# A change to a kernel

A Trainium2 kernel in raw Bass. Each change is traced through the code before it is run; then its result is given, and at the end why.

## The inputs

From the reference program:

~~~python
D_MODEL = 1024
BATCH = 1
SEQ = 256
DEPTH = 2
PLE_DIM = 256
DIFF_HEADS = 8
DIFF_HEAD_DIM = 64
DIFF_V_DIM = 2 * DIFF_HEAD_DIM
MLA_HEADS = 8
MLA_Q_RANK = 384
MLA_KV_RANK = 256
MLA_NOPE_DIM = 64
MLA_ROPE_DIM = 32
MLA_V_DIM = 64
ROPE_THETA = 10000.0
REL_BUCKETS = 32
REL_MAX_DIST = 128
DENSE_FF = 2816
N_EXPERTS = 8
TOP_K = 2
EXPERT_FF = 3584
EXPERT_BLOCK = 128
Q_BLOCK = 128
EPS = 1e-5
DEEPNORM_ALPHA = (2.0 * DEPTH) ** 0.25
DEEPNORM_BETA = (8.0 * DEPTH) ** -0.25
N_DENSE = (DEPTH + 1) // 2
N_MOE = DEPTH // 2
DIFF_Q_COLS = DIFF_HEADS * 2 * DIFF_HEAD_DIM
DIFF_K_COLS = DIFF_HEADS * 2 * DIFF_HEAD_DIM
DIFF_V_COLS = DIFF_HEADS * DIFF_V_DIM
GATE_COLS = 2 * D_MODEL
IN_SIZES = (DIFF_Q_COLS, DIFF_K_COLS, DIFF_V_COLS, MLA_Q_RANK, MLA_KV_RANK, MLA_ROPE_DIM, GATE_COLS)
IN_SPLIT_IDX = [sum(IN_SIZES[:j + 1]) for j in range(len(IN_SIZES) - 1)]
IN_COLS = sum(IN_SIZES)
GRID_W = 64
EPS_2 = 1e-6
A_HEADS = 8
A_KV_HEADS = 2
A_HEAD_DIM = 64
A_BLOCK = 128
def setup_inputs(seed=0):
    out = dict(first_inputs(seed))
    for name, value in second_inputs(seed + 1).items():
        if name != "x":
            out[name + "_2"] = value
    return out
def setup_inputs(seed=0):
    import zlib
    import numpy as np
    out = dict(_drawn_inputs(seed))
    spreads = {}
    factors = {'b_gate': 4.847,
     'diff_subln_g': 3.43,
     'mla_q_norm_g': 4.995,
     'mla_kv_norm_g': 7.088,
     'q_norm_g_2': 8.0,
     'k_norm_g_2': 8.0}
    for name, (base, spread) in spreads.items():
        noise = np.random.default_rng([zlib.crc32(name.encode()), seed]).standard_normal(out[name].shape)
        drawn = base * np.exp(spread * noise) if base else spread * noise
        out[name] = jnp.asarray(drawn.astype(out[name].dtype))
    for name, factor in factors.items():
        out[name] = (out[name] * factor).astype(out[name].dtype)
    return out
~~~

## The kernel

This version passes the check below. Parts that the changes do not touch are left out, as marked.

~~~python
import math
from contextlib import ExitStack
from dataclasses import dataclass
import concourse.bass as bass
from concourse import mybir
from concourse.alu_op_type import AluOpType as ALU
F32 = mybir.dt.float32
F32R = mybir.dt.float32r
I32 = mybir.dt.int32
I16 = mybir.dt.int16
ACT = mybir.ActivationFunctionType
AX = mybir.AxisListType
# ... lines 13 to 18 left out
SLOTS = 96
# ... lines 20 to 42 left out
class Counts:
    def __init__(self, new):
        self.new, self.sems, self.n, self.known, self.found = new, {}, {}, None, {}
    def up(self, name, *keys, by=1):
        if name not in self.sems:
            self.sems[name] = self.new(name)
        self.n[name] = self.n.get(name, 0) + by
        for key in keys:
            self.found[key] = (self.sems[name], self.n[name])
        return self.sems[name], by
    def at(self, *key):
        if self.known is None:
            return None, 0
        return self.known[key]
# ... lines 57 to 236 left out
        self.units, self.unit, self.end, self.whole, self.before = [], {}, [], [], []
# ... lines 238 to 365 left out
        for ex in range(8):
# ... lines 367 to 429 left out
            o += [("t0",) + k for k in K]
            for k in range(1, 6):
                scan = step == 1 and k < 3
                o += [("lq", k) + c for c in K]
                if scan:
                    o += [("s1", l, 0, k - 1)]
                if k in (3, 4):
                    o += [("kd",) + K[k - 3]]
                if k == 5:
                    o += [("dr",) + c for c in K]
                o += [("lu", k) + c for c in K]
                if scan:
                    o += [("s2", l, 0, k - 1)]
                if step == 1 and k == 3:
                    o += [("zn", l)]
            o += fill[1:2] + [("zsig", l)] if step == 0 else []
            o += [("du", l, step)]
            if step == 0:
                o += [("M0", l, 1, d) for d in range(2)]
        for n in range(2):
            o += [("s1", l, 1, n), ("s2", l, 1, n)]
        o += [("dend", l), fill[2], ("odT", l)] + fill[3:]
    def ffn2(self, l):
        a, m, o = self.a, self.m, self.order
        o += [("rms", f"f2{l}"), ("fstart", l)]
        xt = [("xT", f"f2{l}", 1)]
        for cb in range(6):
            for k in range(2):
                o += self.gemm(("up", l, cb, k), "ffn2", m.xT, a["w_up_2"][l], "b", 8, 2816 * k + 512 * cb,
                               min(512, 2816 - 512 * cb), xt)
        self.gemms["up", l, 0, 0].fresh = f"f2{l}"
        need = [("hT2", l, c) for c in range(6)]
        dn = [self.gemm(("dn", l, cb), "ffn2", m.hT2, a["w_down_2"][l], "a", 22, 512 * cb, 512, need) for cb in range(2)]
        o += dn[0][0:1] + [("fend", l)] + dn[0][1:2] + [("flast", l)] + dn[0][2:] + dn[1]
        if l == 1:
            o += [("out", "out")]
class Engine:
    def __init__(self, k, e):
        self.e, self.p, self.m, self.a, self.c = e, k.plan, k.m, k.a, k.counts
        self.at = k.counts.at
        self.prev, self.next_unit, self.tiles = None, 0, 2
        self.last_held = self.p.last
    def up(self, name, *keys):
        sem, by = self.c.up(name, *keys)
        self.prev = (sem, self.c.n[name])
        return sem, by
    def first_inverse(self, K):
        _, step, d = K
        return self.m.A[d][d] if step else self.m.kd[d]
    def spread(self, t, d):
        return self.m.R[d][:, 4:8, :].rearrange("p a b -> p (a b)") if t else self.m.kd[d]
    def psum(self, *key):
        return self.m.ps[self.p.slot[key]]
    def run(self):
        order, j = self.p.order, 0
        while j < len(order):
            if order[j][0] == "begin":
                n = j
                while order[n][0] != "finish":
                    n += 1
                self.experts(j + 1, n)
                j = n
            else:
                self.step(j)
            j += 1
    def step(self, j):
        self.j = j
        n = min(self.p.end[j] + AHEAD, len(self.p.units))
        if j <= self.last_held:
            n = min(n, self.p.next_block)
        self.ahead(n)
        self.do(self.p.order[j])
    def more(self):
        self.ahead(min(self.p.end[self.j] + 1 + AHEAD, len(self.p.units)))
    def ahead(self, n):
        while self.next_unit < n:
            self.weights(self.next_unit)
            self.next_unit += 1
    def weights(self, u):
        pass
# ... lines 510 to 516 stand in the diff
        self.restore(state)
        self.c.n = n
        with self.e.Else():
            self.tiles = 1
            for j in range(j0, j1):
                self.step(j)
    def state(self):
        return self.prev, self.next_unit
    def restore(self, state):
        self.prev, self.next_unit = state
class Tensor(Engine):
    def __init__(self, k, e):
        super().__init__(k, e)
        self.n, self.open, self.free, self.opened = 0, set(), [(), (), (), ()], None
        self.used = [0, 0, 0, 0]
    def state(self):
        return super().state(), self.n, set(self.open), list(self.free), list(self.used)
    def restore(self, state):
        super().restore(state[0])
        self.n, self.open, self.free, self.used = state[1], set(state[2]), list(state[3]), list(state[4])
# ... lines 537 to 543 stand in the diff
        few, self.prev = self.prev, None
        least = {k: v for k, v in self.c.n.items()}
        self.restore(state)
        self.c.n = n
        with self.e.Else():
            self.tiles = 2
            for j in range(j0, j1):
                self.step(j)
        self.prev = few
        self.c.n.update(least)
    def fill(self, key, *free):
        s = min((s for s in range(4) if s not in self.open), key=lambda s: self.used[s])
        self.touch(s)
        for f in self.free[s]:
            self.e.wait_ge(*self.at(*f))
        self.free[s] = free
        self.p.slot[key] = s
        return self.m.ps[s]
    def touch(self, s):
        self.n += 1
        self.used[s] = self.n
    def close(self, *key):
        s = self.p.slot[key]
        self.open.discard(s)
        self.touch(s)
    def do(self, step):
        what, a = step[0], step[1:]
        if what == "u":
            self.unit(*a)
        elif what == "embed":
            self.e.wait_ge(*self.at("ld", "ident"))
            for t in range(2):
                self.normed("x0", t)
        elif what == "tables":
            ps = self.fill(("step",), ("dt",))
            self.e.wait_ge(*self.at("ld", "tb"))
            self.e.wait_ge(*self.at("ld", "step"))
            self.e.matmul(ps[:, 0:8], self.m.step[:, :], self.m.tb[:, :], start=True, stop=True) \
                .then_inc(*self.up("mm_table", ("full", "step")))
        elif what == "far":
            self.distances(*a)
        elif what == "bias":
            self.bias(*a)
        elif what == "cT":
            self.e.wait_ge(*self.at("lnorm", a[0], 1))
            self.turned("mla", self.m.cq, ("cqT", a[0]), 0, 3)
            self.turned("mla", self.m.ck, ("ckT", a[0]), 0, 2)
        elif what == "qTm":
            self.e.wait_ge(*self.at("rope", a[0]))
            q4 = self.m.qr[:, :, :].rearrange("p t (h n) -> p t h n", h=8)
            for nm, src in (("q", q4), ("k", self.m.kk)):
                for h0 in (0, 4):
                    self.heads("mla", src, ("hT" + nm, a[0], h0), h0, 4, 96)
        elif what == "ms":
            self.mla_scores(*a)
        elif what == "mt":
            self.turn_scores("mla", self.m.sm_, ("mt",) + a, ("mexp",) + a, a[1] % 2, 3)
        elif what == "mp":
            self.mla_values(*a)
        elif what == "dstart":
            self.e.wait_ge(*self.at("ob", a[0], 3))
            self.turned("diff", self.m.ob, ("obT", a[0]), 0, 4)
        elif what == "ds":
            self.diff_scores(*a)
        elif what == "dt":
            self.diff_turn(*a)
        elif what == "dp":
            self.diff_values(*a)
        elif what == "oaT":
            self.e.wait_ge(*self.at("dnorm", a[0]))
            self.turned("merge", self.m.oa, ("oaT",) + a, a[1], 4)
        elif what == "mT":
            self.e.wait_ge(*self.at("m", *a))
            self.turned("merge", self.m.m, ("mT",) + a, 4 * a[1], 4)
        elif what == "ln" or what == "rms":
            for t in range(1 if a[0] in self.p.split else 2):
                self.normed(a[0], t)
        elif what == "second":
            self.normed(a[0], 1)
        elif what == "pT":
# ... lines 624 to 694 left out
    def unit(self, g, j):
# ... lines 696 to 740 left out
        else:
            tiles = range(2)
            if early:
# ... lines 744 to 753 left out
                tiles = ()
            for t in tiles:
# ... lines 756 to 906 left out
    def counts(self):
        self.e.wait_ge(*self.at("cnt"))
        self.most = self.e.value_load(self.m.cnt[0:1, 0:1], min_val=0, max_val=256)
# ... lines 910 to 920 left out
    def whole(self, g, j):
        e, m, G, u = self.e, self.m, self.p.gemms[g], self.p.unit[g, j]
        ex, pair, last = g[1], g[0] == "e13", j == len(G.units) - 1
# ... lines 924 to 934 left out
        if self.tiles == 1:
# ... lines 936 to 990 left out
    def lift(self, ex):
# ... lines 992 to 994 left out
        n = SLOTS if self.tiles == 1 else 128
# ... lines 996 to 999 left out
    def upper(self, ex):
        e, m = self.e, self.m
        ps = self.fill(("xu", ex))
        if self.tiles == 1:
# ... lines 1004 to 1024 left out
    def across(self, ex, cb):
# ... lines 1026 to 1028 left out
        if self.tiles == 1:
# ... lines 1030 to 1037 left out
    def scatter(self, q):
# ... lines 1039 to 1048 left out
        for c in range(2):
            out = ps[:, 512 * c:512 * c + 512]
            if self.tiles == 2:
# ... lines 1052 to 1297 left out
class Scalar(Engine):
# ... lines 1299 to 1318 left out
    def do(self, step):
# ... lines 1320 to 1389 left out
        elif what == "counts":
            e.wait_ge(*self.at("cnt"))
            self.most = e.value_load(m.cnt[0:1, 0:1], min_val=0, max_val=256)
        elif what == "lift":
            e.wait_ge(*self.at("full", "xe", a[0], 0))
            n = SLOTS if self.tiles == 1 else 128
            e.activation(m.xe[:, 0:4, 0:n], bands(self.psum("xe", a[0]), 8)[:, 0:4, 0:n], ACT.Copy) \
                .then_inc(*self.up("a_moe", ("xe", a[0], 0)))
        elif what == "upper" and self.tiles == 2:
# ... lines 1399 to 1407 left out
        elif what == "across":
            ex, cb = a
            e.wait_ge(*self.at("full", "ac", ex, cb))
            if self.tiles == 1:
# ... lines 1412 to 1460 left out
            e.wait_ge(*self.at("full", "odT", *a))
            for y, b, q in MIXED:
                e.activation(blocks_of(m.obT3[0])[:, :, q], mixed(self.psum("odT", *a))[:, :, y, b], ACT.Copy) \
                    .then_inc(*self.up("hi_merge2", ("hiT", "odT", y) + a))
        elif what == "mdT":
            self.high("merge2", ("mdT",) + a, bands(self.psum("mdT", *a), 4), m.mT2[0][:, 4 * a[1]:4 * a[1] + 4, :])
        elif what == "fend":
            self.convolved(a[0], 5, 0)
        elif what == "flast":
            self.convolved(a[0], 5, 1)
    def gate_of_expert(self, g, ps):
        e, m, ex, cb = self.e, self.m, g[1], g[2]
        if cb > 1:
            e.wait_ge(*self.at("full", "ac", ex, cb - 2))
        elif ex:
            e.wait_ge(*self.at("full", "ac", ex - 1, 6 - cb))
        if self.tiles == 1:
            e.wait_ge(*self.at("full", *g))
            e.activation(m.hb[:, cb % 2, 0, 0:384].rearrange("p (i n) -> p i n", i=3),
                         ps[:, 0:768].rearrange("p (i c n) -> p i c n", i=3, c=2)[:, :, 0, :], ACT.Silu) \
                .then_inc(*self.up("a_moe", ("hbs", ex, cb)))
            return
        e.wait_ge(*self.at("full", "low", *g))
        e.activation(m.hb[:, cb % 2, 0, :], ps[:, 0:512], ACT.Silu).then_inc(*self.c.up("a_low", ("hbslow", ex, cb)))
        e.wait_ge(*self.at("full", *g))
        e.activation(m.hb[:, cb % 2, 1, :], ps[:, 0:512], ACT.Silu).then_inc(*self.up("a_moe", ("hbs", ex, cb)))
    def product(self, g, G):
        e, m, nm = self.e, self.m, g[0]
        if nm in ("bo", "bd", "wo", "w2", "w3", "oat", "od", "wo2", "dn"):
            if nm == "w3":
                cb, n = g[1], G.w // 128
                e.wait_ge(*self.at("ev", "w3", cb))
                e.activation(m.hT[0][:, 4 * cb:4 * cb + n, :],
                             m.tmp[:, 0:2 * G.w].rearrange("p (k n) -> p k n", n=256), ACT.Copy) \
                    .then_inc(*self.up("hi_ffn", ("hiT", "hT", cb)))
            return
        ps = self.psum(*g)
        if nm == "g":
            return
        if nm == "e13":
            self.gate_of_expert(g, ps)
            return
        e.wait_ge(*self.at("full", *g))
        if nm in ("q", "k"):
            dst = m.qT if nm == "q" else m.kT
            e.activation(dst[:, 4 * g[2]:4 * g[2] + 4, :], bands(ps, 4), ACT.Copy).then_inc(*self.up("a_qkv", ("ev",) + g))
        elif nm == "v":
            e.activation(m.v[:, :, 512 * g[2]:512 * g[2] + 512], bands(ps), ACT.Copy) \
                .then_inc(*self.up("a_qkv", ("ev",) + g))
        elif nm in ("cq", "ck"):
            dst = m.cq if nm == "cq" else m.ck
            e.activation(dst[:, :, :], bands(ps)[:, :, 0:G.w], ACT.Copy).then_inc(*self.up("a_latent", ("ev",) + g))
        elif nm == "uq":
            e.activation(m.qr[:, :, G.n0:G.n0 + G.w], bands(ps)[:, :, 0:G.w], ACT.Copy) \
                .then_inc(*self.up("a_latent", ("ev",) + g))
        elif nm == "ukv":
            cb = g[2]
            for t in range(2):
                pv = ps[:, t * 512:t * 512 + 512].rearrange("p (h n) -> p h n", h=4)
                e.activation(m.kk[:, t, 4 * cb:4 * cb + 4, 0:64], pv[:, :, 0:64], ACT.Copy)
                ins = e.activation(m.vm[:, t, 4 * cb:4 * cb + 4, :], pv[:, :, 64:128], ACT.Copy)
            ins.then_inc(*self.up("a_latent", ("ev",) + g))
        elif nm == "w1":
            if g[1]:
                e.wait_ge(*self.at("ev", "w3", g[1] - 1))
            e.activation(m.sgm[:, 0:2 * G.w], ps[:, 0:2 * G.w], ACT.Sigmoid).then_inc(*self.up("a_ffn", ("sgm", g[1])))
        elif nm == "pp":
            gP = m.gP if g[1] == 0 else m.gP1
            e.activation(gP[:, :, g[2], :], bands(ps), ACT.Copy).then_inc(*self.up("a_ple", ("ev",) + g))
        elif nm == "pg":
            if g[2]:
                e.wait_ge(*self.at("py", g[1], 0))
            e.activation(m.gE[:, :, :], bands(ps), ACT.Sigmoid).then_inc(*self.up("a_ple", ("ev",) + g))
        elif nm == "pr":
            c, o = g[1], 8 if g[1] == 0 else 0
            if c == 0:
                e.activation(m.lgt[:, :, :], bands(ps)[:, :, 0:8], ACT.Copy).then_inc(*self.up("a_route", ("logits",)))
            else:
                e.wait_ge(*self.at("py", 1, c - 1))
            e.activation(m.gE1[:, :, o:THIRD], bands(ps)[:, :, o:THIRD], ACT.Sigmoid).then_inc(*self.up("a_ple", ("ev",) + g))
# ... lines 1541 to 1547 stand in the diff
                ins = e.activation(m.yb[:, 0, 0:768], ps[:, 0:768], ACT.Copy)
            else:
                ins = e.activation(m.yb[:, 0, :], ps[:, :], ACT.Copy)
                if ex < 7:
                    ins = e.activation(m.yb[:, 1, :], self.psum("e2u", ex)[:, :], ACT.Copy)
            ins.then_inc(*self.up("a_moe", ("ev",) + g))
            if ex < 7:
                rows = self.a["yd"][256 * ex:256 * ex + 256, :]
                e.wait_ge(*self.prev)
                e.wait_ge(*self.at("ld", "blank", ex))
                if self.tiles == 1:
                    e.dma_start(rows[0:96, 0:768], m.yb[0:96, 0, 0:768]).then_inc(*self.c.up("stored", by=16))
                    e.dma_start(rows[0:96, 768:1024].rearrange("(i p) n -> p i n", p=32),
                                m.yb[96:128, 0, 0:768].rearrange("p (i n) -> p i n", i=3)) \
                        .then_inc(*self.c.up("stored", ("stored", ex), by=16))
                else:
                    for t in range(2):
# ... lines 1565 to 1571 stand in the diff
            e.activation(m.cin[g[2] % 2][:, :, 2:258], bands(ps, 4), ACT.Copy).then_inc(*self.up("a_conv", ("ev",) + g))
        elif nm == "zb":
            zr, k = m.odn[:, :, :, :].rearrange("p t h n -> p t (h n)"), g[2]
            if k == 0:
                e.activation(m.bd[:, :, :], bands(ps)[:, :, 0:32], ACT.Copy).then_inc(*self.up("a_beta", ("bdv", g[1])))
            to, of = (slice(240, 512), slice(0, 272)) if k else (slice(0, 240), slice(32, 272))
            for r, t, y in ROWS:
                ins = e.activation(zr[r, y, to], bands(ps)[r, t, of], ACT.Copy)
            ins.then_inc(*self.up("a_conv", ("ev",) + g))
        elif nm == "gm":
            e.activation(m.gm[:, (g[2] + 2) % 4], bands(ps), ACT.Sigmoid).then_inc(*self.up("a_gate2", ("ev",) + g))
        elif nm == "qa":
            e.activation(m.qk[:, :, 0:8, :], ps[:, :].rearrange("p (t h n) -> p t h n", t=2, n=64), ACT.Copy) \
                .then_inc(*self.up("a_grid", ("ev",) + g))
        elif nm == "ka":
            pv = ps[:, :].rearrange("p (t h n) -> p t h n", t=2, n=64)
            e.activation(m.qk[:, :, 8:10, :], pv[:, :, 0:2, :], ACT.Copy)
            e.activation(m.va[:, :, :, :], pv[:, :, 2:4, :], ACT.Copy).then_inc(*self.up("a_grid", ("ev",) + g))
        elif nm == "up":
            _, l, cb, k = g
            n = G.w // 128
            if (cb, k) == (0, 0):
                e.wait_ge(*self.at("ld", "cwf", l))
                e.wait_ge(*self.at("fzero", l))
            if cb:
                self.convolved(l, cb - 1, k)
                e.wait_ge(*self.at("ftap", l, cb - 1, k))
            e.activation(m.ci[k][:, 0:n, 1:257], ps[:, 0:2 * G.w].rearrange("p (c n) -> p c n", c=n), ACT.Copy) \
                .then_inc(*self.up("a_ffn2", ("ev",) + g))
            e.wait_ge(*self.prev)
            if cb > 1:
                e.wait_ge(*(self.at("hT2", l, cb - 2) if k else self.at("fm", l, cb - 2)))
            for c in range(n):
                wc = m.cwf[:, 22 * k + 4 * cb + c, 0:1]
                ins = e.activation(m.co[cb % 2][k][:, c, :], m.ci[k][:, c, 0:256], ACT.Copy, scale=wc)
            ins.then_inc(*self.up("a_ffn2", ("tap0", l, cb, k)))
    def convolved(self, l, cb, k):
        e, m, co = self.e, self.m, self.m.co[cb % 2]
        n = min(512, 2816 - 512 * cb) // 128
        if k == 0:
            e.wait_ge(*self.at("ftap", l, cb, 0))
            if cb:
                e.wait_ge(*self.at("fm", l, cb - 1))
            e.activation(m.sgf[:, 0:n, :], co[0][:, 0:n, :], ACT.Sigmoid).then_inc(*self.up("a_ffn2", ("fsg", l, cb)))
        else:
            e.wait_ge(*self.at("fm", l, cb))
            e.activation(m.hT2[0][:, 4 * cb:4 * cb + n, :], co[1][:, 0:n, :], ACT.Copy) \
                .then_inc(*self.up("hi_ffn2", ("hiT", "hT2", l, cb)))
    def beta(self, l, k):
        e, m = self.e, self.m
        if k == 0:
            e.wait_ge(*self.at("ld", "al1", l))
            e.wait_ge(*self.at("ld", "al0", l))
            e.activation(m.al[:, 0, :], m.al[:, 0, :], ACT.Exp)
            e.wait_ge(*self.at("sp0", l))
            e.activation(m.sp[:, :, :], m.sp[:, :, :], ACT.Exp).then_inc(*self.up("a_beta", ("sp1", l)))
        elif k == 1:
            e.wait_ge(*self.at("sp2", l))
            e.activation(m.sp[:, :, :], m.sp[:, :, :], ACT.Ln).then_inc(*self.up("a_beta", ("sp3", l)))
        else:
            e.wait_ge(*self.at("dl", l))
            e.activation(m.bd[:, :, 0:16], m.bd[:, :, 0:16], ACT.Sigmoid).then_inc(*self.up("a_beta", ("beta", l)))
    def heads(self, stage, key, dst, h0, hc, dk):
        self.e.wait_ge(*self.at("full", *key))
        self.e.activation(dst[:, h0:h0 + hc, :],
                          self.psum(*key)[0:dk, 0:hc * 256].rearrange("p (h n) -> p h n", h=hc), ACT.Copy) \
            .then_inc(*self.up("a_" + stage, key))
    def soft(self, stage, s, mx, sm, b, parts, ready, key, src=None):
        src = s[:, b] if src is None else src
        self.e.wait_ge(*self.at(*ready))
        for j in range(2):
            for q, o, n in parts:
                c = 2 * j + q
                ins = self.e.activation(s[:, b, j, o:o + n], src[:, j, o:o + n], ACT.Exp, bias=mx[:, b, c:c + 1],
                                        accum_out=sm[:, b, c:c + 1])
        ins.then_inc(*self.up("a_" + stage, key))
    def layernorm(self, tag):
        self.root(("ln", tag, 0))
        if tag != "f1":
            self.tile_high(tag, 0)
# ... lines 1652 to 1741 left out
class Vector(Engine):
# ... lines 1743 to 1764 left out
    def do(self, step):
# ... lines 1766 to 1843 left out
        elif what == "index":
            ex = a[0]
            if ex:
                for h in range(2 if ex == 1 else self.tiles):
# ... lines 1848 to 1852 left out
        elif what == "lift":
# ... lines 1854 to 1856 left out
            n = SLOTS if self.tiles == 1 else 128
# ... lines 1858 to 2187 left out
    def product(self, g, G):
# ... lines 2189 to 2194 left out
        if nm == "e2":
            e.wait_ge(*self.at("full", *g))
            if self.tiles == 1:
# ... lines 2198 to 2262 left out
        elif nm == "e13":
            ex, cb = g[1:]
            if self.tiles == 1:
# ... lines 2266 to 2373 left out
    def experts(self, j0, j1):
        self.e.wait_ge(*self.at("cnt"))
        self.most = self.e.value_load(self.m.cnt[0:1, 0:1], min_val=0, max_val=256)
# ... lines 2377 to 2569 left out
        before = (l, step, 0) if n else (l, 0, 1)
# ... lines 2571 to 2637 left out
class Pool(Engine):
# ... lines 2639 to 2646 left out
    def experts(self, j0, j1):
        self.e.wait_ge(*self.at("cnt"))
        self.most = self.e.value_load(self.m.cnt[0:1, 0:1], min_val=0, max_val=256)
        super().experts(j0, j1)
    def load(self, key, dst, src):
        n = len(self.landed)
        if n >= NLOAD:
            self.e.wait_ge(*self.landed[n - NLOAD])
        name = f"load{n % NLOAD}"
        self.e.dma_start(dst, src).then_inc(*self.c.up(name, ("ld",) + key, by=16))
        self.landed.append((self.c.sems[name], self.c.n[name]))
    def rows(self, key, dst, src, n):
        self.load(key, dst, src.broadcast_to([128, n]))
    def run(self):
        m, a = self.m, self.a
        self.load(("pq",), m.pq[:, :], a["positions_q"])
        self.load(("pk",), m.pk[:, :], a["positions"].partition_broadcast(128).rearrange("p a n -> p (a n)"))
        self.load(("tb",), m.tb[:, :], a["rel_bias_table"])
        self.load(("step",), m.step[:, :], a["c_step"])
        self.load(("own",), m.own[:, :], a["c_own"])
        self.rows(("invf",), m.invf[:, :], a["c_invf"], 16)
        self.load(("cmask",), m.cmask[:, :], a["c_cmask"])
        super().run()
    def do(self, step):
        e, m, w, what, a = self.e, self.m, self.a, step[0], step[1:]
        if what == "angles":
            e.wait_ge(*self.at("cos"))
            self.latent_rows(0)
        elif what == "lnorm":
            i = a[0]
            if i:
                e.wait_ge(*self.at("lam", 0))
            for k, nm in enumerate(("lambda_q1", "lambda_k1", "lambda_q2", "lambda_k2")):
                self.rows(("lq", i, k), m.lq[:, k, :], w[nm][i:i + 1, :], 64)
        elif what == "dstart":
            i = a[0]
            e.wait_ge(*self.at("ob", i, 3))
            self.rows(("sg", i), m.sg[:, :], w["diff_subln_g"][i:i + 1, :], 128)
            for cb in range(4):
                for t in range(2):
                    self.rows(("g", i, cb, t), m.g[:, cb, t, :], w["b_gate"][i:i + 1, 512 * cb:512 * cb + 512], 512)
        elif what == "oaT" and a[1] == 0:
            i = a[0]
            e.wait_ge(*self.at("dnorm", i))
            e.wait_ge(*self.at("ev", "bo", i, 1))
            self.rows(("lg", i), m.lg[:, :], w["ln_mix_g"][i:i + 1, :], 1024)
            self.rows(("lb", i), m.lb[:, :], w["ln_mix_b"][i:i + 1, :], 1024)
        elif what == "mT" and a[1] == 1:
            i = a[0]
            e.wait_ge(*self.at("full", "mT", i, 1))
            self.load(("pf", i), (m.pf if i == 0 else m.pf1)[:, :, :], w["p"][i].rearrange("a (t p) d -> p (a t) d", p=128))
            if i == 0:
                self.rows(("fg", 0), m.fg[:, :], w["ln_ffn_g"][0:1, :], 1024)
                self.rows(("fb", 0), m.fb[:, :], w["ln_ffn_b"][0:1, :], 1024)
                for ex in range(8):
                    blank = w["yd"][256 * ex:256 * ex + 256, :].rearrange("(p s) n -> p (s n)", p=128)
                    self.load(("blank", ex), blank, w["c_blank"])
            else:
                self.rows(("rv",), m.rv[:, :], w["c_rev"], 8)
                self.load(("tri",), m.tri[:, :, :], w["c_tri"])
                self.rows(("iota",), m.iota[:, :], w["c_iota"], 256)
                self.load(("tok",), m.tokf[:, :, :], w["c_tok"])
        elif what == "ln" and a[0] == "f0":
            e.wait_ge(*self.at("ln", "f0", 1))
            self.latent_rows(1)
        elif what == "rows":
            for t in range(2):
                e.wait_ge(*self.at("ln", "m1", t))
                self.load(("xd", t), w["xd"][128 * t:128 * t + 128, :], m.x[:, t, :])
        elif what == "index":
            ex = a[0]
            e.wait_ge(*self.at("idx", ex))
            if ex == 0:
                for t in range(2):
                    e.wait_ge(*self.at("ld", "xd", t))
            else:
                e.wait_ge(*self.at("full", "e13", ex - 1, 0))
            if ex and self.tiles == 1:
                self.taken("xg0", ("xg", ex, 0), m.xg[0:SLOTS, 0, :], w["xd"], m.idx[0:SLOTS, 0:1])
                return
            for h in range(2):
                self.taken(f"xg{h}", ("xg", ex, h), m.xg[:, h, :], w["xd"], m.idx[:, h:h + 1])
        elif what == "fetch":
            t = a[0]
            if t:
                e.wait_ge(*self.at("combined", 0))
# ... lines 2733 to 2739 stand in the diff
            e.wait_ge(*self.at("full", "e13", 7, 0))
            for h in range(self.tiles):
                e.wait_ge(*self.at("xg", 7, h))
            self.rows(("fg", 1), m.fg1[:, :], w["ln_ffn_g"][1:2, :], 1024)
            self.rows(("fb", 1), m.fb1[:, :], w["ln_ffn_b"][1:2, :], 1024)
        elif what == "rms" and a[0] == "n0":
            e.wait_ge(*self.at("full", "e2", 7))
            self.rows(("gn", "n0"), m.gn[:, :], w["norm_mix_g_2"][0:1, :], 1024)
            for u in (self.p.next_block, self.p.next_block + 1):
                _, _, kc, _, wd = self.p.units[u]
                n = kc * wd
                e.wait_ge(*self.at("hi", u))
                e.tensor_tensor(m.lo[u % NHL][:, 0:n], m.raw[u % NRAW][:, 0:n], m.hi[u % NHL][:, 0:n].bitcast(F32), ALU.subtract) \
                    .then_inc(*self.up("p_lo", ("lo", u)))
        elif what == "mdT" and a[1] == 1:
            l = a[0]
            e.wait_ge(*self.at("md", *a))
            self.rows(("gn", f"f2{l}"), m.gn[:, :], w["norm_ffn_g_2"][l:l + 1, :], 1024)
        elif what == "fend" and a[0] == 0:
            e.wait_ge(*self.at("hT2", 0, 5))
            self.rows(("gn", "n1"), m.gn[:, :], w["norm_mix_g_2"][1:2, :], 1024)
        elif what == "cstart":
            l = a[0]
            e.wait_ge(*self.at("xT", f"n{l}", 1))
            self.load(("cw", l), m.cw[:, :, :], w["dn_conv_w_2"][l])
            self.load(("gr", l), m.gr[:, :, :, :], w["c_grid"])
            self.rows(("gg", l, 0), m.gg[:, 0, :], w["q_norm_g_2"][l:l + 1, :], 64)
            self.rows(("gg", l, 1), m.gg[:, 1, :], w["k_norm_g_2"][l:l + 1, :], 64)
            self.rows(("al0", l), m.al[:, 0, :], w["dn_a_log_2"][l].rearrange("(x d) h -> x (d h)", x=1), 16)
            self.rows(("al1", l), m.al[:, 1, :], w["dn_dt_bias_2"][l].rearrange("(x d) h -> x (d h)", x=1), 16)
            self.load(("mk", l), m.mk[:, :, :], w["c_dn"])
            self.rows(("ng", l), m.ng[:, :], w["dn_out_norm_g_2"][l:l + 1, :], 64)
        elif what == "dd":
            l = a[0]
            e.wait_ge(*self.at("beta", l))
            e.wait_ge(*self.at("ld", "mk", l))
            e.wait_ge(*self.at("full", "gp", l, 3))
            e.wait_ge(*self.at("full", "ctr", l, 2))
            for t in range(2):
                for d in range(2):
                    e.tensor_tensor(self.spread(t, d).rearrange("p (h n) -> p h n", h=8),
                                    m.bd[:, t, 16 + 8 * d:24 + 8 * d].unsqueeze(2).broadcast_to([128, 8, 64]),
                                    m.mk[:, 1 - d, :].unsqueeze(1).broadcast_to([128, 8, 64]), ALU.mult) \
                        .then_inc(*self.up("p_delta", ("spread", l, t, d)))
        elif what == "zsig":
            zs, zr = m.zs[:, :, :], m.odn[:, :, :, :].rearrange("p t h n -> p t (h n)")
            e.wait_ge(*self.at("zsg", *a))
            e.tensor_tensor(zs, zs, zr, ALU.mult).then_inc(*self.up("p_delta", ("zr",) + a))
        elif what == "zn":
            l = a[0]
            zs = m.zs[:, :, :].rearrange("p t (h n) -> p (t h) n", n=64)
            e.wait_ge(*self.at("zr", l))
            e.wait_ge(*self.at("ld", "ng", l))
            e.tensor_tensor(zs, zs, m.ng[:, :].unsqueeze(1).broadcast_to([128, 16, 64]), ALU.mult) \
                .then_inc(*self.up("p_delta", ("zn", l)))
        elif what == "gram":
            for d in range(2):
                self.delta_decayed(*a, d)
        elif what == "M0":
            self.delta_mask(0, *a)
        elif what == "lq":
            self.delta_mask(*a)
        elif what == "kd":
            l, step, d = a
            t = step ^ d
            heads = lambda x_: x_.rearrange("p (h n) -> p h n", h=8)
            e.wait_ge(*(self.at("full", "o", l, 0, 1) if step else self.at("full", "t0", l, 0, d)))
            e.tensor_tensor(heads(m.kd[d][:, :]), heads(m.qkv[:, 1, t, :]),
                            m.dsm[:, 2, t, 8 * d:8 * d + 8].unsqueeze(2).broadcast_to([128, 8, 64]), ALU.mult) \
                .then_inc(*self.up("p_delta", ("kd",) + a))
        elif what == "fstart":
            l = a[0]
            e.wait_ge(*self.at("xT", f"f2{l}", 1))
            self.load(("cwf", l), m.cwf[:, :, :], w["ffn_conv_w_2"][l])
    def taken(self, name, key, dst, src, index):
        self.e.indirect_dma_start(dst, None, src, bass.IndirectOffsetOnAxis(ap=index, axis=0)) \
            .then_inc(*self.c.up(name, key, by=16))
    def latent_rows(self, i):
        m, w = self.m, self.a
        self.rows(("gq", i), m.gq[:, :], w["mla_q_norm_g"][i:i + 1, :], 384)
# ... lines 2820 to 2843 left out
class Sync(Engine):
# ... lines 2845 to 2847 left out
    def run(self):
        e, m, p = self.e, self.m, self.p
        e.dma_start(m.ident[:, :], self.a["c_ident"]).then_inc(*self.c.up("ident", ("ld", "ident"), by=16))
        for t in range(2):
            e.dma_start(m.x[:, t, :], self.a["x"][0, t * 128:t * 128 + 128, :]).then_inc(*self.c.up(f"x{t}", ("ld", "x", t), by=16))
        o = 0
        for u, (_, _, kc, _, w) in enumerate(p.units):
# ... lines 2855 to 2858 left out
            e.dma_start(m.raw[u % NRAW][:, 0:kc * w], src).then_inc(*self.c.up(f"raw{u % NRAW}", ("raw", u), by=16))
        e.wait_ge(*self.at("ev", "dn", 1, 0))
        for t in range(2):
            e.wait_ge(*self.at("ev", "dn", 1, 1, t))
            e.dma_start(self.out[0, t * 128:t * 128 + 128, :], m.x[:, t, :]).then_inc(*self.c.up("result", ("result",), by=16))
# ... lines 2864 to 2971 left out
~~~

## The check

Each version is built for the chip and then run in the instruction-level simulator with its race detector on. The run must end, and the outputs must be finite and agree with the reference within bounds. A version can fail by a data race, a semaphore race, a deadlock, NaN or inf, wrong values, a read of memory that it has not written, or a refusal by the build. The simulator fills memory that was never written with NaN and refuses most reads of bytes that still belong to an earlier tile. The race detector takes semaphore waits and drains, with what follows from them, as order. Queue order serves between TensorE's matmuls and transposes, except in the row-tile case below; on another engine it does not order a compute instruction's write after an earlier compute instruction's read, whatever the distance. It also counts as data races, when nothing orders them, two engines on one PSUM bank and 32-partition quadrant, reads included; two matmuls from different row tiles of one tiling mode into one bank and quadrant; and two Pool instructions in which different Q7 cores both read or both write the same 16 partitions, the cores being counted from each operand's start partition. A wait on an engine's compute instruction covers its earlier compute instructions. Most reads of SBUF or PSUM bytes last written under another tensor's name are refused, padding included.

## Change 1, to the kernel above

~~~diff
--- before.py
+++ after.py
@@ -510,7 +510,7 @@
     def experts(self, j0, j1):
         state = self.state()
         n = dict(self.c.n)
-        with self.e.If(self.most > SLOTS):
+        with self.e.If(self.most > 70):
             self.tiles = 2
             for j in range(j0, j1):
                 self.step(j)
@@ -537,7 +537,7 @@
     def experts(self, j0, j1):
         state = self.state()
         n = dict(self.c.n)
-        with self.e.If(self.most <= SLOTS):
+        with self.e.If(self.most <= 70):
             self.tiles = 1
             for j in range(j0, j1):
                 self.step(j)
@@ -1541,7 +1541,7 @@
         elif nm == "e2":
             ex = g[1]
             if ex:
-                e.wait_ge(*self.at("stored", ex - 1))
+                e.wait_ge(*self.at("stored" if self.tiles == 1 else "stored_all", ex - 1))
             if self.tiles == 1 and ex == 7:
                 ins = e.activation(m.yb[:, 0, 0:512], ps[:, 0:512], ACT.Copy)
             elif self.tiles == 1:
@@ -1565,7 +1565,7 @@
                         for c in range(2):
                             cols = rows[128 * t:128 * t + 128, :].rearrange("r (i c n) -> r c i n", i=4, c=2)[:, c]
                             e.dma_start(cols, m.yb[:, t, 512 * c:512 * c + 512].rearrange("p (i n) -> p i n", i=4)) \
-                                .then_inc(*self.c.up("stored", ("stored", ex), by=16))
+                                .then_inc(*self.c.up("stored_all", ("stored_all", ex), by=16))
         elif nm == "dc":
             if g[2] == 2:
                 e.wait_ge(*self.at("tap", g[1], 0))
@@ -2733,7 +2733,7 @@
             else:
                 e.wait_ge(*self.at("row"))
                 e.wait_ge(*self.at("ld", "blank", 7))
-                e.wait_ge(*self.at("stored", 6))
+                e.wait_ge(*self.at("stored" if self.tiles == 1 else "stored_all", 6))
             for s in range(2):
                 self.taken(f"yg{s}", ("yg", t, s), m.yg[:, s, :], w["yd"], m.row[:, s, t:t + 1])
         elif what == "gains":
~~~

### Trace

1. Hunks, in order.
 - Base `experts`: the `If` bound goes from `SLOTS` (96) to 70. It picks the branch for Scalar, Vector and Pool, tiles=2 first.
 - `Tensor.experts`: the bound becomes `<= 70`, tiles=1 first.
 - Scalar `e2`: before writing `m.yb`, the wide branch waits on key `stored_all` instead of `stored`.
 - Scalar wide DMAs `m.yb` -> `yd`: they increment new semaphore `stored_all`.
 - Pool `fetch`: the wait before the gather of `yd` into `m.yg` picks its key by `self.tiles`.

2. Do all engines take the same branch? `self.most > 70` and `self.most <= 70` are complements. Scalar, Pool, Vector and Tensor all print `value_load(self.m.cnt[0:1, 0:1], ...)` after waiting for `cnt`. At 70 all go narrow; at 71 all go wide. Consistent.

3. Which branch will the data take? 256 tokens times TOP_K 2 over 8 experts gives a mean of 64. The largest load is probably above 70, so the wide branch probably runs. `SLOTS` is still 96, so the narrow branch with at most 70 rows fits `m.xg[0:SLOTS, 0, :]` and the `rows[0:96, ...]` store.

4. What did `stored` mean before? `up` records `found[key]` last-writer-wins, and the base runs tiles=2, then `self.c.n = n`, then tiles=1. Narrow expert ex<7 gives two increments of 16 and records 32(ex+1); wide gives four, 64(ex+1), which the narrow values overwrite. A wide wait on `stored` 0 would have been 32, reachable with only part of expert 0's four stores landed. The split removes that ambiguity.

5. New values. Wide: `stored_all` 0 = 64, 3 = 256, 6 = 448. Each key is set on every one of the four DMAs, so the last count stands. Only the wide branch records it, so nothing overwrites it. At ex=1 Scalar waits for 64, the sum of all increments issued so far, so no partial mix of DMAs can meet it. At ex=4 it is 256; at ex=7 it is 448, and expert 7 stores nothing. The rewrite of `m.yb` is therefore ordered after the reads.

6. Are the names known? On the first pass `at` returns `None, 0` while `known` is None; the wide trace registers `stored_all` 0..6. `self.c.n = n` drops its running count afterwards, but `found` and `sems` keep it, and no printed later code increments it. `stored` is now raised only in the narrow branch: 32, 64, ..., 224.

7. Can `fetch` hang? Pool ends `experts` with tiles=1. Were `fetch` placed after `finish`, it would ask `stored` for 224 while the wide run leaves it at 0. The step order near `for ex in range(8):` is left out. The neighbouring `gains` branches on `self.tiles` in the same way, and `fetch` itself now chooses by it, which fits a place between `begin` and `finish`. Inside, the wide trace takes 448 and the narrow one 224. The printed lines do not show the place; this stays the main doubt.

8. Does 448 cover the gather? It covers all wide stores of experts 0 to 6. DMA data has landed at the full count, as the Trainium skill's DMA page states for completion semaphores. `blank` 7 is awaited too, and each store waited for `("ld", "blank", ex)`.

9. Other wide waits now exercised. Gate: the extra increment goes to `a_low`, while `a_moe` gets one `hbs` in both branches, so common counts agree there. `e2` raises `a_moe` once in both. Pool `xg`: expert 0 gives 16 on `xg0` and `xg1` in both branches; wide expert 7 gives 128 on each; narrow records `xg0` 128 as well. `xg` ex 1 is recorded only by the wide branch beyond expert 0. `gains` waits for both halves when tiles=2. Consistent.

10. Store shapes: `rows` is 128 x 1024, split i=4, c=2, n=128; the destination [128, 4, 128] matches 512 columns of `yb`. These instructions were already built, so no new operand arises. Scalar waits on `self.prev` before issuing, so its copies are complete.

11. Tensor: few-branch counts are restored by `c.n.update(least)`; whether wide extras all use separate semaphores lies in omitted lines. Any other user of `stored` is likewise unseen.

12. Weighing: every printed wait inside the branches has a matching producer in its own branch or outside the branches. The riskiest access is the wide rewrite of `m.yb`, closed by `stored_all` at 64·ex. The remaining risks are the place of `fetch` (a hang) and unseen wide code running for real. A pass is forecast, with moderate confidence.

Verdict before the run: it passes the check (chance of passing: 64 in 100).

### Result

The version passed the check.

## Why change 1 passed

A near version failed with a semaphore race:

~~~text
SemaphoreRace: Activation (I-2664) waits for semaphore $145 stored >= 32, which can be met by Activation (I-2605) (incremented it to 16), Activation (I-2606) (incremented it to 32) and also by Activation (I-2607) (incremented it to 48), Activation (I-2608) (incremented it to 64): on hardware the wait may pass after either.
~~~

From that version to this one:

~~~diff
--- before.py
+++ after.py
@@ -1542,5 +1542,5 @@
             ex = g[1]
             if ex:
-                e.wait_ge(*self.at("stored", ex - 1))
+                e.wait_ge(*self.at("stored" if self.tiles == 1 else "stored_all", ex - 1))
             if self.tiles == 1 and ex == 7:
                 ins = e.activation(m.yb[:, 0, 0:512], ps[:, 0:512], ACT.Copy)
@@ -1566,5 +1566,5 @@
                             cols = rows[128 * t:128 * t + 128, :].rearrange("r (i c n) -> r c i n", i=4, c=2)[:, c]
                             e.dma_start(cols, m.yb[:, t, 512 * c:512 * c + 512].rearrange("p (i n) -> p i n", i=4)) \
-                                .then_inc(*self.c.up("stored", ("stored", ex), by=16))
+                                .then_inc(*self.c.up("stored_all", ("stored_all", ex), by=16))
         elif nm == "dc":
             if g[2] == 2:
@@ -2734,5 +2734,5 @@
                 e.wait_ge(*self.at("row"))
                 e.wait_ge(*self.at("ld", "blank", 7))
-                e.wait_ge(*self.at("stored", 6))
+                e.wait_ge(*self.at("stored" if self.tiles == 1 else "stored_all", 6))
             for s in range(2):
                 self.taken(f"yg{s}", ("yg", t, s), m.yg[:, s, :], w["yd"], m.row[:, s, t:t + 1])
~~~

The weakest place is the wide branch's reuse of `m.yb`. The base `experts`, which Scalar uses, traces wide first and narrow second, and `self.found[key] = (self.sems[name], self.n[name])` keeps the last value. With one shared name, key `("stored", 0)` ended at the narrow 2·16 = 32, while the wide branch posts four increments, 64 in all.

The near run shows this: I-2664 waits for `stored >= 32`, which I-2605 and I-2606 can meet, and also I-2607 and I-2608. The pair is likely expert 0's four wide stores and the wait before expert 1's copy into `m.yb`. The message also shows that the wide branch runs at bound 70. In the passing kernel `SLOTS` = 96 likely kept that branch from running.

Here `.then_inc(*self.c.up("stored_all", ("stored_all", ex), by=16))` is recorded only by the wide branch. The waits become 64 for expert 1, up to 448 for expert 7 and for `fetch`, each the sum of everything issued so far. The deciding rule, that a wait must not be satisfiable by an increment it did not count, unless that increment is ordered after the wait or after the counted ones, fits the message; the Trainium skill's DMA page says likewise that only the full count means all data has landed.

On a chip. No chip run of this version is shown, and a pass in the simulator leaves that open.

The trace in hindsight. The forecast was right. Step 4 decided it: it found the overwritten 32 that the near run reports, and step 5 closed it with 64, 256 and 448, which recount correctly. Step 10 has one false detail: `rows` is 256 x 1024, and it is the slice `rows[128 * t:128 * t + 128, :]` that is 128 x 1024; the destination shape it gives is right. Step 3's wide branch was a guess from the mean load of 64; the near run's four increments per expert confirm it. Step 7's doubt over where `fetch` stands rested on left-out lines: after `finish`, Pool would have `tiles` = 1 and wait for `stored` 224, which a wide run never raises, so the pass places it inside the branch. Step 11's unseen wide counts and other users of `stored` also rested on left-out lines; the pass shows no fault there on these inputs. The narrow branch at bound 70 was not run.

To carry over. When a changed bound makes the other branch of a twice-traced block run, check for each semaphore whether both branches raise it equally often under one key, since the later trace's value replaces the earlier. Where counts differ, check that each branch waits on a value only its own increments reach, equal to all of them except those ordered after the wait or after the counted ones.
